# A change to a kernel

A Trainium2 kernel in raw Bass. Each change is traced through the code before it is run; then its result is given, and at the end why.

## The inputs

From the reference program:

~~~python
D_MODEL = 1024
BATCH = 1
SEQ = 256
DEPTH = 2
DEC_BATCH = 8
DEC_SEQ = 16
PAST_LEN = 256
CHUNK = 64
MIX_WIDTH = D_MODEL
CONV_CH = 512
CONV_K = 31
POOL_CH = MIX_WIDTH - CONV_CH
POOL_WINDOWS = (2, 4, 8, 16)
POOL_GROUPS = 4
POOL_GC = POOL_CH // POOL_GROUPS
POOL_HIST = 15
D_FF = 2816
N_EXPERTS = 8
TOP_K = 2
EXPERT_FF = 2816
N_DENSE = (DEPTH + 1) // 2
N_MOE = DEPTH // 2
EPS = 1e-6
kernel_name = 'hybrid_conv_pool_stream_step'
_drawn_inputs = setup_inputs
def setup_inputs(seed: int = 0) -> dict:
    key = jax.random.key(seed)
    ks = jax.random.split(key, 24)
    f32 = jnp.float32
    def nrm(k, shape, s):
        return s * jax.random.normal(k, shape, f32)
    return {
        'x_prompt': nrm(ks[0], (BATCH, SEQ, D_MODEL), 1.0),
        'x_sample': nrm(ks[1], (DEC_BATCH, DEC_SEQ, D_MODEL), 1.0),
        'state_conv': nrm(ks[2], (DEPTH, DEC_BATCH, CONV_K - 1, CONV_CH), 0.5),
        'state_pool': nrm(ks[3], (DEPTH, DEC_BATCH, POOL_HIST, POOL_CH), 1.0),
        'norm_mix': 1.0 + nrm(ks[4], (DEPTH, D_MODEL), 0.05),
        'w_in': nrm(ks[5], (DEPTH, D_MODEL, 2 * CONV_CH + POOL_CH), D_MODEL ** -0.5),
        'conv_w': nrm(ks[6], (DEPTH, CONV_K, CONV_CH), CONV_K ** -0.5),
        'conv_b': nrm(ks[7], (DEPTH, CONV_CH), 0.02),
        'conv_ln_g': 1.0 + nrm(ks[8], (DEPTH, CONV_CH), 0.05),
        'conv_ln_b': nrm(ks[9], (DEPTH, CONV_CH), 0.02),
        'pool_w': nrm(ks[10], (DEPTH, POOL_GROUPS, POOL_GC, POOL_GC), POOL_GC ** -0.5),
        'pool_scale': 1.0 + nrm(ks[11], (DEPTH, POOL_CH), 0.1),
        'w_out': nrm(ks[12], (DEPTH, MIX_WIDTH, D_MODEL), MIX_WIDTH ** -0.5),
        'norm_ffn': 1.0 + nrm(ks[13], (DEPTH, D_MODEL), 0.05),
        'dense_w_gate': nrm(ks[14], (N_DENSE, D_MODEL, D_FF), D_MODEL ** -0.5),
        'dense_w_up': nrm(ks[15], (N_DENSE, D_MODEL, D_FF), D_MODEL ** -0.5),
        'dense_w_down': nrm(ks[16], (N_DENSE, D_FF, D_MODEL), D_FF ** -0.5),
        'router_w': nrm(ks[17], (N_MOE, D_MODEL, N_EXPERTS), D_MODEL ** -0.5),
        'router_b': nrm(ks[18], (N_MOE, N_EXPERTS), 0.01),
        'moe_w_gate': nrm(ks[19], (N_MOE, N_EXPERTS, D_MODEL, EXPERT_FF), D_MODEL ** -0.5),
        'moe_w_up': nrm(ks[20], (N_MOE, N_EXPERTS, D_MODEL, EXPERT_FF), D_MODEL ** -0.5),
        'moe_w_down': nrm(ks[21], (N_MOE, N_EXPERTS, EXPERT_FF, D_MODEL), EXPERT_FF ** -0.5),
        'norm_final': 1.0 + nrm(ks[22], (D_MODEL,), 0.05),
    }
def setup_inputs(seed=0):
    import zlib
    import numpy as np
    out = dict(_drawn_inputs(seed))
    spreads = {}
    factors = {}
    for name, (base, spread) in spreads.items():
        noise = np.random.default_rng([zlib.crc32(name.encode()), seed]).standard_normal(out[name].shape)
        drawn = base * np.exp(spread * noise) if base else spread * noise
        out[name] = __import__('jax').numpy.asarray(drawn.astype(out[name].dtype))
    for name, factor in factors.items():
        out[name] = (out[name] * factor).astype(out[name].dtype)
    return out
~~~

## The kernel

This version passes the check below. Parts that the changes do not touch are left out, as marked.

~~~python
from contextlib import ExitStack
import numpy as np
import concourse.bass as bass
from concourse import mybir
F32 = mybir.dt.float32
F32R = mybir.dt.float32r
I32 = mybir.dt.int32
U32 = mybir.dt.uint32
ALU = mybir.AluOpType
ACT = mybir.ActivationFunctionType
AXX = mybir.AxisListType.X
P = 128
D = 1024
KD = D // P
SEQ = 256
NSEQ, DSEQ = 8, 16
TOK = SEQ + NSEQ * DSEQ
NTB = TOK // P
CH = 512
NCB = CH // P
TAPS = 31
CHIST = TAPS - 1
# ... lines 23 to 29 left out
TILE = 2048
CSEG = CHIST + DSEQ
CEXT = CHIST + SEQ + NSEQ * CSEG
PSEG = PHIST + DSEQ
PEXT = PHIST + SEQ + NSEQ * PSEG
WIN = TOK
C_CB, C_LG, C_LB, C_PS, C_NF, C_CW = 0, 8, 16, 24, 32, 40
NPRM = C_CW + LAYERS * TAPS * NCB
# ... lines 38 to 40 left out
A_BLK, B_BLK, P_BLK = [0, 1, 8, 9], [2, 3, 10, 11], [4, 5, 6, 7]
WOUT_TILES = [2, 3, 0, 1]
WOUT_SLOT = [0, 1, 4, 5]
STATES = [(True, 0, 4), (True, 4, 4), (True, 0, 0), (False, 0, 3), (False, 3, 3), (False, 6, 2), (False, 0, 0)]
NST, NPST = len(STATES), 3
ST_BANK = [5, 2, 5, 6, 7, 0, 1]
PST_BUF = [0, 1, 1]
Z_BANK = [6, 7, 0, 1]
TB_ORDER = [2, 0, 1]
# ... lines 50 to 56 stand in the diff
def state_stores(i):
# ... lines 58 to 64 stand in the diff
GEN_WOUT = [[1] * 4, [8, 8, 9, 8]]
GEN_DENSE = [2, 2, 1, 1, 2, 2]
DENSE_UNITS = NF * NTB
PAIRS = NE // 2
NX = 6
MOE_SLOT = [2, 3, 0, 1, 4, 5]
MOE_GEN = [9, 9, 8, 8, 10, 9]
MOE_ORDER = [(0, k) for k in ("g0", "g1", "u0", "u1")]
for _c in range(1, NX - 1):
    MOE_ORDER += [(_c, k) for k in ("g0", "g1", "u0", "u1")] + [(_c - 1, "d0"), (_c - 1, "d1")]
# ... lines 75 to 88 left out
def build(nc, a):
    ctx = ExitStack()
    with ctx:
        base = 16512
        at = {}
        def place(name, floats, dt=F32, offset=None, parts=P):
            o = at["next"] if offset is None else offset
            t = nc.alloc_sbuf_tensor_at(name, [parts, floats], dt, offset=base + o)
            if offset is None:
                at["next"] = (o + floats * 4 + 31) // 32 * 32
            at[name] = o
            return t
        def sem(name):
            return ctx.enter_context(nc.semaphore(name))
        at["next"] = 0
        raw = place("raw", 6 * TILE)
        w_hi = place("w_hi", 6 * TILE, F32R)
        w_lo = place("w_lo", 6 * TILE, F32R)
        x = place("x", NTB * D)
        a_hi = place("a_hi", KD * TOK, F32R)
        a_lo = place("a_lo", KD * TOK, F32R)
        e_floats = NCB * (CEXT + PEXT)
        ext = place("ext", e_floats)
        ident = place("ident", P)
        mean_w = place("mean_w", P)
        prm = place("prm", NPRM)
        rw = place("rw", KD * NE)
        cinv = place("cinv", 16)
        stat = place("stat", 12)
        mhalf = place("mhalf", 1)
        ssq = place("ssq", 2 * NTB)
        s0 = (at["next"] + 31) // 32 * 32
        hist = place("hist", 3 * CH, offset=s0)
        pool_w = place("pool_w", NCB * P, offset=s0)
        sgm = place("sgm", WIN, offset=s0 + 2048)
        win_a = place("win_a", 271, offset=s0 + 3584)
# ... lines 125 to 130 stand in the diff
        ft_hi = place("ft_hi", 2 * FT, F32R, offset=at["ext"] + D * 4)
        ft_lo = place("ft_lo", 2 * FT, F32R, offset=at["ext"] + D * 4 + 2048)
        silu = place("silu", FT, offset=s0 + 4096)
        act_b = place("act_b", FT, offset=s0 + 5120)
        assert base + s0 + 6144 <= 229344
        oh, ol = at["a_hi"], at["a_lo"]
        xt = place("xt", KD * TOK, offset=oh)
        xT_hi = [place(f"xT_hi{i}", D, F32R, offset=oh + 4096 * i) for i in range(2)]
        xT_lo = [place(f"xT_lo{i}", D, F32R, offset=ol + 4096 * i) for i in range(2)]
# ... lines 140 to 175 left out
        h = ext[:, 0:NTB * D]
        onehot = ext[:, NTB * D:NTB * D + NTB * P]
        iota = ext[:, NTB * D + NTB * P + D:NTB * D + NTB * P + D + P]
        gbc = ext[:, NTB * D + NTB * P:NTB * D + NTB * P + D]
        xbuf = ext[:, 0:D]
        ybuf = ext[:, D:2 * D]
        back = [ext[:, 2 * D:3 * D], xbuf]
        x_rows = nc.dram_tensor("x_rows", (NE * NTB * P, D), F32, kind="Internal").ap()
        y_rows = nc.dram_tensor("y_rows", (NE * P, D), F32, kind="Internal").ap()
        ps = ctx.enter_context(nc.psum_tensor("ps", [P, 8, 512], F32))
        def cext(c):
            return ext[:, c * CEXT:(c + 1) * CEXT]
        def pext(g):
            o = NCB * CEXT + g * PEXT
            return ext[:, o:o + PEXT]
        def c_sample(c, off, n):
            return cext(c)[:, CHIST + SEQ:].rearrange("p (s t) -> p s t", t=CSEG)[:, :, off:off + n]
        def p_sample(g, off, n):
# ... lines 194 to 209 stand in the diff
        def state_rows(i):
            pooled, _, n = STATES[i]
            rows, seg = (PHIST, PSEG) if pooled else (CHIST, CSEG)
            return rows + seg * max(n - 1, 0)
        def state_cols(i, c):
            pooled, s, n = STATES[i]
            e = pext(c) if pooled else cext(c)
            hist_n, seg = (PHIST, PSEG) if pooled else (CHIST, CSEG)
            o = SEQ if n == 0 else hist_n + SEQ + s * seg + DSEQ
            return e[:, o:o + state_rows(i)]
        S = {n: sem(n) for n in (
# ... lines 221 to 227 left out
            "conv_step conv_a_done diag_ready pe_conv_done y_ready "
            "y_turned ve_ready ln_rstd_ready shift_ready yn_ready yn_turned c_done c_hi c_lo "
            "poolw_loaded z_in z_done z_hi z_lo "
            "wout_used y_blk x_added "
# ... lines 232 to 243 left out
        def slot(t, i):
            return t[:, i * TILE:(i + 1) * TILE]
        def load(sp, s, uses, src, rows):
            if not isinstance(uses, int) or uses > 0:
                sp.wait_ge(lo_ready[s], uses)
            sp.dma_start(slot(raw, s).rearrange("p (k n) -> p k n", k=rows), src).then_inc(loaded[s], 16)
        def make_hi(act, s, uses):
            act.wait_ge(loaded[s], uses * 16 + 16)
            act.activation(slot(w_hi, s), slot(raw, s), ACT.Copy).then_inc(hi_ready[s], 1)
        def make_lo(dve, s, uses):
            dve.wait_ge(hi_ready[s], uses + 1)
            dve.tensor_tensor(slot(w_lo, s), slot(raw, s), slot(w_hi, s).bitcast(F32), ALU.subtract)\
# ... lines 256 to 258 left out
        def ht_view(t, tb, half):
            four = t[:, half * 4 * TOK:(half + 1) * 4 * TOK].rearrange("p (k t) -> p k t", t=TOK)
            return four[:, :, tb * P:(tb + 1) * P]
# ... lines 262 to 271 left out
        class Dense:
# ... lines 273 to 275 left out
            def at(self, k):
# ... lines 277 to 292 left out
        class Item:
# ... lines 294 to 298 left out
            def at(self, c, kind):
# ... lines 300 to 332 left out
        PRM_ROWS = [(c, a[name].rearrange("l (k p) -> (l k) p", p=P)) for c, name in (
            (C_CB, "conv_b"), (C_LG, "conv_ln_g"), (C_LB, "conv_ln_b"), (C_PS, "pool_scale"))]
# ... lines 335 to 340 left out
        def sp_tile(sp, f, kind, c, c_expr):
            load(sp, f.slot(kind, c), f.uses(kind, c), dense_src(kind, c_expr), 2 if kind == "d" else KD)
        def sp_expert_tile(sp, it, c, kind):
            k, i = it.at(c, kind), int(kind[1])
            s = MOE_SLOT[k % 6]
            sp.wait_ge(lo_ready[s], it.uses(k))
            if kind[0] == "x":
                both = slot(raw, s).rearrange("p (k m n) -> p k m n", k=4, m=2)
                sp.dma_start(both[:, :, 0], of_expert(gate_rows, it.e, i)[:, :, 5 * 512:]).then_inc(loaded[s], 16)
                sp.dma_start(both[:, :, 1], of_expert(up_rows, it.e, i)[:, :, 5 * 512:]).then_inc(loaded[s], 16)
            elif kind[0] == "d":
                sp.dma_start(slot(raw, s).rearrange("p (k n) -> p k n", k=2),
                             of_expert(down_rows, it.e, 2 * c + i)).then_inc(loaded[s], 16)
            else:
                rows = gate_rows if kind[0] == "g" else up_rows
                sp.dma_start(slot(raw, s).rearrange("p (k n) -> p k n", k=4),
                             of_expert(rows, it.e, i)[:, :, c * 512:(c + 1) * 512]).then_inc(loaded[s], 16)
        def sp_dense(sp, f):
            def tiles(g, l, shift, k):
                for kind, c in g.tiles(l):
                    if c + shift < NF:
                        sp_tile(sp, g, kind, c, k + c)
            for l in f.units_of(0, 3):
                tiles(f, l, 0, 0)
            with sp.Fori(0, 3) as k:
                for l in f.units_of(3, 2):
                    tiles(f.at(k), l, 0, 2 * k)
            for l in f.units_of(3, 2):
                tiles(f.at(3), l, 6, 6)
        def units_loop(eng, f, fn):
# ... lines 371 to 374 left out
            with eng.Fori(0, rounds) as k:
                for l in f.units_of(head, 2):
                    g = f.at(k)
                    g.step = 2 * k
                    fn(g, l, 0)
            for l in f.units_of(head, 2):
                fn(f.at(rounds), l, 2 * rounds)
        def wanted(kind, c, shift, end=NF):
            return c + shift < (end if kind == "d" else end + 1)
        MAIN = [Item(e, e, 0) for e in range(NE)]
        def fullest(eng):
            eng.wait_ge(S["cnt_ready"], 1)
            return eng.value_load(cnt_i[0:1, NE:NE + 1], min_val=0, max_val=TOK)
        def mixture(eng, item, before=None, after=None):
            largest = None
            for it in MAIN:
# ... lines 391 to 399 left out
        dense = Dense(0)
        def overflow(eng, body, largest, after):
# ... lines 402 to 405 left out
            with eng.If(largest > P):
                with eng.Fori(0, NE) as e:
                    n = eng.value_load(cnt_i[0:1, bass.ds(e, 1)], min_val=0, max_val=TOK)
# ... lines 409 to 415 left out
        def _(sp):
            def store(l, i):
                pooled, s0_, n = STATES[i]
                sp.wait_ge(S["st_copied"], NST * l + i + 1)
                rows, seg = (PHIST, PSEG) if pooled else (CHIST, CSEG)
# ... lines 421 to 423 left out
                src = stage_p[b] if pooled else stage_c[:, b * CH:(b + 1) * CH]
                done = f"stp_stored{b}" if pooled else "stc_stored"
                for j in range(max(n, 1)):
                    sp.dma_start(dst[s0_ + j], src[j * seg:j * seg + rows, :]).then_inc(S[done], 16)
            xp = a["x_prompt"][0].rearrange("(t p) d -> t p d", p=P)
            rows = [xp[0], xp[1], a["x_sample"].rearrange("s t d -> (s t) d")]
            for tb in TB_ORDER:
                sp.dma_start(x[:, tb * D:(tb + 1) * D], rows[tb]).then_inc(S[f"x_loaded{tb}"], 16)
                if tb == TB_ORDER[1]:
                    sp.dma_start(gbc, GAINS[0].to_broadcast([P, D])).then_inc(S["gain_loaded"], 16)
            for l in range(LAYERS):
                w = a["w_in"][l].rearrange("(k p) n -> p k n", p=P)
                for s, t in zip(WIN_SLOT[l], WIN_TILES):
                    if l == 0 and s == 0:
                        for m in range(2):
                            sp.dma_start(block_of(raw, 0, m), w[:, :, t * 256 + m * P:t * 256 + (m + 1) * P])\
                              .then_inc(loaded[0] if m else S["first_loaded"], 16)
                        for n in range(LAYERS):
                            sp.dma_start(prm_rows[0:TAPS * NCB, (1 + n) * P:(2 + n) * P],
                                         a["conv_w"][n].rearrange("j (c p) -> (j c) p", p=P))\
                              .then_inc(S["prm_loaded_sp"], 16)
                        continue
                    load(sp, s, GEN_WIN[l][s], w[:, :, t * 256:(t + 1) * 256], KD)
                w = a["w_out"][l].rearrange("(t k p) n -> t p k n", p=P, k=2)
                for s, t in enumerate(WOUT_TILES):
                    load(sp, WOUT_SLOT[s], GEN_WOUT[l][s], w[t], 2)
# ... lines 450 to 461 stand in the diff
                if it.done is None:
                    return
                sp.wait_ge(S["y_stored"], 16 * 2 * NTB)
                sp.wait_ge(S["x_turned"], 2 * it.n)
                sp.dma_start(xbuf, x_rows.rearrange("(b p) d -> b p d", p=P)[bass.ds(NTB * it.e + it.blk, 1)]
                             .rearrange("o p d -> (o p) d")).then_inc(S["x_again"], 16)
                for c, kind in MOE_ORDER:
                    sp_expert_tile(sp, it, c, kind)
            for e, c, kind in list(MOE_MAIN)[2:]:
                sp_expert_tile(sp, MAIN[e], c, kind)
            mixture(sp, item)
        def act_square(act, n, i):
# ... lines 474 to 476 left out
            elif n < 4:
                act.wait_ge(S["x_added"], 6 * (n - 1) + 2 * i + 2)
            act.activation(ext[:, tb * D:(tb + 1) * D], x[:, tb * D:(tb + 1) * D], ACT.Square,
# ... lines 480 to 521 left out
        def expert_hi(act, it, k):
# ... lines 523 to 526 left out
            act.activation(slot(w_hi, s), slot(raw, s), ACT.Copy).then_inc(hi_ready[s], 1)
        def expert_silu(act, it, c):
            act.wait_ge(S["tile_used"], it.used(it.at(c, "g1" if c < 5 else "x1")))
# ... lines 530 to 542 left out
        def expert_y(act, it):
            act.wait_ge(S["tile_used"], it.used(it.at(5, "d0")))
# ... lines 545 to 548 left out
        def expert_ye(act, it):
            for i in range(2):
                if i == 0:
                    act.wait_ge(S["ye_half"], it.n - LAST + 1)
                else:
                    act.wait_ge(S["tile_used"], it.used(it.at(5, "d0")))
                act.activation(ye_hi[i][:, :], ps[:, i, :], ACT.Copy).then_inc(S["ye_hi_ready"], 1)
        @block.scalar
        def _(act):
# ... lines 558 to 561 left out
            for l in range(LAYERS):
# ... lines 563 to 566 left out
                def first_hi(m):
                    act.wait_ge(loaded[0] if m else S["first_loaded"], 16)
                    act.activation(block_of(w_hi, 0, m), block_of(raw, 0, m), ACT.Copy)\
# ... lines 570 to 577 left out
                if l == 0:
                    make_hi(act, 1, GEN_WIN[l][1])
                    act.wait_ge(S["prm_turned"], 1)
                    act.activation(prm[:, :], ps[:, 6, 0:NPRM], ACT.Copy).then_inc(S["prm_ready"], 1)
# ... lines 582 to 584 left out
                for c in range(NCB):
                    act.wait_ge(S["hist_turned"], NCB * l + c + 1)
                    act.activation(c_sample(c, 0, CHIST), ps[:, 2 + c, 0:240].rearrange("p (s t) -> p s t", t=CHIST),
# ... lines 588 to 590 left out
                def sigmoid(c):
# ... lines 592 to 594 left out
                    act.activation(sgm[:, :], ps[:, WIN_BANK[B_BLK[c]], 0:TOK], ACT.Sigmoid)\
# ... lines 596 to 608 left out
                def diagonals(i, first, end):
                    c = 2 + i
                    for j in range(first, end):
                        col = C_CW + (l * TAPS + j) * NCB + c
                        act.activation(diag[i][:, j * P:(j + 1) * P], ident[:, :], ACT.Copy,
                                       scale=prm[:, col:col + 1]).then_inc(S["diag_ready"], 1)
# ... lines 615 to 617 left out
                for g in range(NCB):
                    bank = WIN_BANK[P_BLK[g]]
                    act.wait_ge(S["blk_done"], 12 * l + P_BLK[g] + 1)
                    act.activation(pext(g)[:, PHIST:PHIST + SEQ], ps[:, bank, 0:SEQ], ACT.Copy)\
                       .then_inc(S["p_done"], 1)
                    act.activation(p_sample(g, PHIST, DSEQ), streams(ps[:, bank, SEQ:TOK]), ACT.Copy)\
# ... lines 624 to 633 left out
                act.dma_start(pool_w[:, :].rearrange("p (g d) -> p g d", g=NCB),
                              a["pool_w"][l].rearrange("g c d -> c g d")).then_inc(S["poolw_loaded"], 16)
                def bias(c):
                    return prm[:, C_CB + 4 * l + c:C_CB + 4 * l + c + 1]
                def normalize(i):
                    tb = TB_ORDER[i]
                    act.wait_ge(S["shift_ready"], NTB * l + i + 1)
                    act.activation(y_all(i), ln_psum(i), ACT.Identity, scale=ln_rstd[:, tb:tb + 1],
                                   bias=ln_shift[:, tb:tb + 1]).then_inc(S["yn_ready"], 1)
                def gain_silu(i):
                    act.wait_ge(S["yn_turned"], NTB * l + i + 1)
                    for c in range(NCB):
                        ins = act.activation(y_sb(i, c), ps[:, LN_BANK[i], c * P:(c + 1) * P], ACT.Silu,
                                             scale=prm[:, C_LG + 4 * l + c:C_LG + 4 * l + c + 1],
                                             bias=prm[:, C_LB + 4 * l + c:C_LB + 4 * l + c + 1])
                    ins.then_inc(S["c_done"], 1)
                    act.wait_ge(S["c_done"], NTB * l + i + 1)
                    act.activation(ht_view(a_hi, TB_ORDER[i], 0), y_all(i), ACT.Copy).then_inc(S["c_hi"], 1)
                act.wait_ge(lo_ready[2], GEN_WIN[l][2] + 1)
                for i in range(NPST, NST):
                    rows, b = state_rows(i), i - NPST
                    act.wait_ge(S["st_turned"], NST * l + i + 1)
                    act.activation(stage_c[0:rows, b * CH:(b + 1) * CH], ps[0:rows, ST_BANK[i], 0:CH], ACT.Copy)\
                       .then_inc(S["st_copied"], 1)
                make_hi(act, WOUT_SLOT[2], GEN_WOUT[l][2])
# ... lines 659 to 666 stand in the diff
                    if g == 3:
                        normalize(0)
# ... lines 669 to 695 stand in the diff
                    act_square(act, n + 1, 2)
                    act_hT(act, n + 1, 1)
                    act_hT(act, n + 1, 2)
                else:
                    act_xT(act, 0)
                    act.wait_ge(S["wout_used"], 3)
                    expert_hi(act, MAIN[0], 2)
                    expert_hi(act, MAIN[0], 3)
                    act_square(act, n + 1, 1)
# ... lines 705 to 707 left out
                if l == 0:
                    act.wait_ge(S["wout_used"], 2)
                    units_loop(act, dense, lambda f, l, shift: act_unit(act, f, l, shift))
                    act_silu(act, dense, DENSE_UNITS - 1)
                    act_ft(act, dense, DENSE_UNITS - 1)
            first = MAIN[0]
            act.wait_ge(S["y_blk"], NTB * LAYERS)
# ... lines 715 to 718 left out
            def item(it):
                def ahead(c, kind):
                    k = it.at(c, kind) + 6
# ... lines 722 to 727 left out
                for c in range(NX):
                    if c:
                        expert_ft(act, it, c - 1)
                    elif it.follows:
                        expert_ft(act, MAIN[it.n - 1], 5)
                    if c < 5:
                        ahead(c, "g0")
                        ahead(c, "g1")
# ... lines 736 to 745 left out
                    elif it.follows:
                        before = MAIN[it.n - 1]
                        expert_hi(act, it, before.at(5, "d0") + 6)
                        expert_y(act, before)
                    if c == 1 and it.done is None and it.n == 0:
                        act.wait_ge(S["lg_ready"], 1)
                        for tb in range(NTB):
                            act.activation(gate[:, tb * NE:(tb + 1) * NE], lg[:, tb * NE:(tb + 1) * NE], ACT.Exp,
                                           bias=rmax[:, NTB + tb:NTB + tb + 1]).then_inc(S["exp_done"], 1)
# ... lines 755 to 792 left out
        def _(dve):
# ... lines 794 to 798 left out
            def mean_square(n, i):
                tb = TB_ORDER[i]
                dve.wait_ge(S["ssq_done"], NTB * n + i + 1)
                dve.tensor_scalar(stat[:, 3 + tb:4 + tb], stat[:, tb:tb + 1], 1.0 / D, EPS, ALU.mult, ALU.add)\
                   .then_inc(S["ms_ready"], 1)
            def norm_row(n, i):
# ... lines 805 to 810 left out
                dve.scalar_tensor_tensor(out=h[:, tb * D:(tb + 1) * D], in0=x[:, tb * D:(tb + 1) * D],
                                         scalar=stat[:, 6 + tb:7 + tb], in1=gbc, op0=ALU.mult, op1=ALU.mult)\
# ... lines 813 to 819 left out
            def gated(l, c):
# ... lines 821 to 824 left out
                dve.tensor_tensor(cext(c)[:, CHIST:CHIST + SEQ], ps[:, bank, 0:SEQ], sgm[:, 0:SEQ], ALU.mult)
                dve.tensor_tensor(c_sample(c, CHIST, DSEQ), streams(ps[:, bank, SEQ:TOK]), streams(sgm[:, SEQ:TOK]),
                                  ALU.mult).then_inc(S["gated"], 1)
            steps = [0]
            turn = {}
            def conv(l, *jobs):
                for t in range(max(end - first for _, _, first, end in jobs)):
                    for c, sample, first, end in jobs:
                        j = first + t
# ... lines 834 to 847 stand in the diff
                        ins.then_inc(S["conv_step"], 1)
                        steps[0] += 1
                        turn[c, sample] = steps[0]
            def moments(l, i):
                tb = TB_ORDER[i]
                dve.wait_ge(S["y_turned"], NTB * l + i + 1)
                link(dve.bn_stats(out=bn[:, 6 * tb:6 * tb + 6], in_=ps[:, LN_BANK[i], :]))
                link(dve.bn_aggr(out=mean_var[:, 2 * tb:2 * tb + 2], in_=bn[:, 6 * tb:6 * tb + 6]))
                dve.tensor_scalar(ln_ve[:, tb:tb + 1], mean_var[:, 2 * tb + 1:2 * tb + 2], EPS, None, ALU.add)\
                   .then_inc(S["ve_ready"], 1)
            def shift(l, i):
                tb = TB_ORDER[i]
                dve.wait_ge(S["ln_rstd_ready"], NTB * l + i + 1)
                dve.tensor_scalar(ln_shift[:, tb:tb + 1], mean_var[:, 2 * tb:2 * tb + 1], ln_rstd[:, tb:tb + 1], -1.0,
                                  ALU.mult, ALU.mult).then_inc(S["shift_ready"], 1)
            def c_low(l, i):
                tb = TB_ORDER[i]
                dve.wait_ge(S["c_hi"], NTB * l + i + 1)
                dve.tensor_tensor(ht_view(a_lo, tb, 0), y_all(i), ht_view(a_hi, tb, 0).bitcast(F32), ALU.subtract)\
                   .then_inc(S["c_lo"], 1)
            def tile_lo(f, kind, c):
                make_lo(dve, f.slot(kind, c), f.uses(kind, c))
            def act_mul(f, l):
# ... lines 871 to 873 left out
                dve.tensor_tensor(act_b[:, :], ps[:, f.bank(l), FT:2 * FT], silu[:, :], ALU.mult)\
# ... lines 875 to 893 left out
            def expert_act(it, c):
                dve.wait_ge(S["m_silu_done"], it.chunk(c))
                dve.wait_ge(S["tile_used"], it.used(it.at(c, "u1" if c < 5 else "x1")))
                up = ps[:, 5 + 2 * (c % 2), :] if c < 5 else ps[:, 4 + 2 * (c % 2), 256:512]
                dve.tensor_tensor(fact[:, 0:it.width(c)], up, fact[:, 0:it.width(c)], ALU.mult)\
# ... lines 899 to 919 left out
            def add_back(j):
# ... lines 921 to 925 left out
                dve.scalar_tensor_tensor(out=o, in0=back[j % 2], scalar=gate2[:, NTB * r + PLACE[tb]:NTB * r + PLACE[tb] + 1], in1=o,
                                         op0=ALU.mult, op1=ALU.add).then_inc(S["x_added"], 1)
            def add_expert(it):
                dve.wait_ge(S["x_added"], 6 * (it.n - LAST) + 24)
                for i in range(6):
# ... lines 931 to 933 left out
                    dve.scalar_tensor_tensor(out=o, in0=ps[:, 2 + i, :],
                                             scalar=gate[:, bass.ds(it.e + PLACE[tb] * NE, 1)], in1=o,
                                             op0=ALU.mult, op1=ALU.add).then_inc(S["x_added"], 1)
            def add_y(tb, bank):
                for dh in range(2):
                    o = x[:, tb * D + dh * 512:tb * D + dh * 512 + 512]
                    dve.tensor_tensor(o, o, ps[:, bank + dh, :], ALU.add).then_inc(S["x_added"], 1)
            dve.memset(mean_w[:, :], 1.0 / CH).then_inc(S["mean_w_ready"], 1)
            dve.memset(mhalf[:, :], -0.5).then_inc(S["mhalf_ready"], 1)
            for l in range(LAYERS):
                n = 2 * l
                if l == 0:
                    def first_lo(m):
                        dve.wait_ge(hi_ready[0] if m else S["first_hi"], 1)
                        dve.tensor_tensor(block_of(w_lo, 0, m), block_of(raw, 0, m), block_of(w_hi, 0, m).bitcast(F32),
# ... lines 949 to 964 left out
                else:
                    def add(i):
                        dve.wait_ge(S["down_done"], DENSE_UNITS - NTB + i + 1)
                        add_y(TB_ORDER[i], OUT_BANK[TB_ORDER[i]])
                    def add_down(i, dh):
# ... lines 970 to 974 left out
                        dve.tensor_tensor(o, o, ps[:, OUT_BANK[TB_ORDER[i]] + dh, :], ALU.add)\
                           .then_inc(S["x_added"], 1)
                    add(0)
                    ft_low(dense, DENSE_UNITS - 1)
# ... lines 979 to 999 left out
                dve.wait_ge(S["hist_ready"], 2 * NCB * (l + 1))
                conv(l, (0, True, 0, TAPS), (1, True, 0, TAPS), (0, False, 0, TAPS))
                dve.wait_ge(S["conv_step"], steps[0])
# ... lines 1003 to 1016 left out
                for g in range(NCB):
                    dve.wait_ge(S["z_hi"], 4 * l + g + 1)
                    o = (4 + g) * TOK
                    dve.scalar_tensor_tensor(out=a_lo[:, o:o + TOK], in0=ps[:, Z_BANK[g], 0:TOK],
                                             scalar=prm[:, C_PS + 4 * l + g:C_PS + 4 * l + g + 1],
                                             in1=a_hi[:, o:o + TOK].bitcast(F32), op0=ALU.mult,
# ... lines 1023 to 1028 left out
                def add(i):
                    dve.wait_ge(S["y_blk"], NTB * l + i + 1)
                    add_y(TB_ORDER[i], Y_BANK[TB_ORDER[i]])
                def early_lo(i):
                    if i == 0:
                        dve.wait_ge(S["pe_conv_done"], 2 * l + 2)
                    if l == 0:
                        tile_lo(dense, "gu"[i], 0)
                    else:
                        expert_lo(MAIN[0], i)
                n = 2 * l + 1
                add(0)
# ... lines 1041 to 1049 left out
                if l:
                    dve.wait_ge(S["rw_loaded"], 16)
                    g = prm[:, C_NF:C_NF + KD].unsqueeze(2).to_broadcast([P, KD, NE])
                    dve.tensor_tensor(rw[:, :].rearrange("p (k e) -> p k e", e=NE),
                                      rw_raw[:, :].rearrange("p (k e) -> p k e", e=NE), g, ALU.mult)\
                       .then_inc(S["rw_ready"], 1)
                early_lo(1)
                if l == 0:
                    dve_hT(n, 0)
                    add(1)
                    mean_square(n, 1)
                    norm_row(n, 1)
                    add(2)
# ... lines 1063 to 1066 left out
                    units_loop(dve, dense, dve_unit)
                    act_mul(dense, DENSE_UNITS - 1)
            def add_half(dh):
                o = x[:, TB_ORDER[2] * D + dh * 512:TB_ORDER[2] * D + dh * 512 + 512]
                dve.tensor_tensor(o, o, ps[:, Y_BANK[TB_ORDER[2]] + dh, :], ALU.add).then_inc(S["x_added"], 1)
            def route(place, i):
# ... lines 1073 to 1078 left out
                link(dve.scalar_tensor_tensor(out=own, in0=ps[:, LOGIT_BANK[i], 0:NE],
                                              scalar=stat[:, 6 + tb:7 + tb], in1=rb[:, :], op0=ALU.mult, op1=ALU.add))
# ... lines 1081 to 1084 left out
                link(dve.tensor_tensor(pair, pair, side[:, :], ALU.mult))
                link(dve.tensor_reduce(rank[:, i * NE:(i + 1) * NE],
                                       pair.rearrange("p (e j) -> p e j", j=2 * NE), AXX, ALU.add))
                dve.tensor_scalar(mask[:, i * NE:(i + 1) * NE], rank[:, i * NE:(i + 1) * NE], 2.0, None,
                                  ALU.is_lt).then_inc(S["mask_ready"], 1)
            def first_onehot(i):
                tb = TB_ORDER[i]
                return dve.tensor_scalar(onehot[:, tb * P:(tb + 1) * P], iota, post[:, i * NE:i * NE + 1],
                                         mask[:, i * NE:i * NE + 1], ALU.is_equal, ALU.mult)
            expert_lo(MAIN[0], 2)
            add(1)
# ... lines 1096 to 1099 left out
            expert_lo(MAIN[0], 3)
# ... lines 1101 to 1106 left out
            link(dve.tensor_scalar(post[:, 0:2 * NE], ps[:, 0, 0:2 * NE], float(CH), None, ALU.mult))
            first_onehot(0)
            first_onehot(1).then_inc(S["onehot_early"], 1)
            dve.wait_ge(S["y_blk"], NTB * LAYERS)
# ... lines 1111 to 1117 left out
            link(dve.tensor_scalar(post[:, 2 * NE:3 * NE], ps[:, 1, 0:NE], float(CH), None, ALU.mult))
            first_onehot(2).then_inc(S["onehot_ready"], 1)
            link(dve.tensor_scalar(cnt_f[:, 0:NE], ps[:, 1, NE:2 * NE], float(CH), None, ALU.mult))
            link(dve.tensor_reduce(cnt_f[:, NE:NE + 1], cnt_f[:, 0:NE], AXX, ALU.max))
            dve.tensor_copy(cnt_i[:, :], cnt_f[:, :]).then_inc(S["cnt_ready"], 1)
            link(dve.scalar_tensor_tensor(out=post[:, :], in0=post[:, :], scalar=1.0, in1=mask[:, 0:NTB * NE],
                                          op0=ALU.add, op1=ALU.mult))
# ... lines 1125 to 1129 left out
            dve.tensor_scalar(rmax[:, NTB:2 * NTB], rmax[:, 0:NTB], -1.0, None, ALU.mult).then_inc(S["lg_ready"], 1)
# ... lines 1131 to 1133 left out
            dve.tensor_tensor(xrow[:, :], posb[:, 0:n], e384[:, :], ALU.add)
            link(dve.tensor_tensor(yrow[:, :], posb[:, 0:n], e128[:, :], ALU.add))
            link(dve.scalar_tensor_tensor(out=yrow[:, :], in0=posb[:, 0:n], scalar=float(P), in1=yrow[:, :],
                                          op0=ALU.is_lt, op1=ALU.mult))
            for r in range(2):
                dve.scalar_tensor_tensor(out=picked[:, r * n:(r + 1) * n], in0=rank[:, :], scalar=float(r),
                                         in1=xrow[:, :], op0=ALU.is_equal, op1=ALU.mult)
                ins = dve.scalar_tensor_tensor(out=picked[:, (2 + r) * n:(3 + r) * n], in0=rank[:, :], scalar=float(r),
                                               in1=yrow[:, :], op0=ALU.is_equal, op1=ALU.mult)
            link(ins)
            link(dve.tensor_reduce(dest_f[:, :], picked[:, :].rearrange("p (t e) -> p t e", e=NE), AXX, ALU.add))
            link(dve.tensor_scalar(dest_f[:, 2 * NTB:], dest_f[:, 2 * NTB:], float(LAST * P), None, ALU.add))
            dve.tensor_copy(dest[:, :], dest_f[:, :]).then_inc(S["dest_ready"], 1)
            expert_lo(MAIN[0], 4)
            expert_lo(MAIN[0], 5)
            def gates():
                dve.wait_ge(S["exp_done"], NTB)
                link(dve.tensor_tensor(gate[:, :], gate[:, :], mask[:, 0:NTB * NE], ALU.mult))
                link(dve.tensor_reduce(rsum[:, 0:NTB], gate[:, :].rearrange("p (t e) -> p t e", e=NE), AXX, ALU.add))
                link(dve.reciprocal(rsum[:, NTB:2 * NTB], rsum[:, 0:NTB]))
                for tb in range(NTB):
                    ins = dve.tensor_scalar(gate[:, tb * NE:(tb + 1) * NE], gate[:, tb * NE:(tb + 1) * NE],
                                            rsum[:, NTB + tb:NTB + tb + 1], None, ALU.mult)
                link(ins)
                for r in range(2):
                    ins = dve.scalar_tensor_tensor(out=picked[:, r * n:(r + 1) * n], in0=rank[:, :], scalar=float(r),
                                                   in1=gate[:, :], op0=ALU.is_equal, op1=ALU.mult)
# ... lines 1161 to 1220 left out
            def norm_halves(n):
                for i in range(2 * NTB):
# ... lines 1223 to 1226 left out
                    dve.scalar_tensor_tensor(out=h[:, o:o + 512], in0=x[:, o:o + 512], scalar=stat[:, 6 + tb:7 + tb],
                                             in1=gbc[:, dh * 512:(dh + 1) * 512], op0=ALU.mult, op1=ALU.mult)\
# ... lines 1229 to 1241 left out
        def _(pe):
# ... lines 1243 to 1250 left out
            def blk(ap, i, width=TOK):
# ... lines 1252 to 1260 left out
            def logits(i, halves=(0, 1)):
                tb = TB_ORDER[i]
                for k in [k for k in range(KD) if k // 4 in halves]:
# ... lines 1264 to 1268 left out
                    o = (4 * xt_home(i, k // 4) + k % 4) * TOK + tb * P
# ... lines 1270 to 1273 left out
            def keep_warm(n, bank, s):
                for _ in range(n):
                    pe.matmul(ps[:, bank, :], w_hi[:, s * TILE:s * TILE + P], w_hi[:, s * TILE:s * TILE + 512],
# ... lines 1277 to 1281 left out
            def unit_gu(f, l, between=None):
                c, i = divmod(l, NTB)
                tb = TB_ORDER[i]
                if i == 0:
                    for kind in "gu":
# ... lines 1287 to 1291 left out
                def moving(w, k):
                    return w[:, s * TILE:(s + 2) * TILE].rearrange("p (g k n) -> p g k n", g=2, k=KD)[:, :, k, :]
                for k in range(KD):
                    if between and k == 3:
                        between()
                    o = k * TOK + tb * P
# ... lines 1298 to 1305 left out
            def unit_down(f, l, shift, halves=False):
# ... lines 1307 to 1317 left out
                for i, dh in order:
                    o = b * FT + i * P
                    m = s * TILE + i * D + dh * 512
# ... lines 1321 to 1333 left out
            def expert_in(it, c, kind):
                k, half = it.at(c, kind), int(kind[1])
# ... lines 1336 to 1338 left out
                for q in range(4):
                    o, m = (4 * half + q) * P, s * TILE + q * 512
# ... lines 1341 to 1349 left out
            def expert_out(it, c, kind):
                k, half = it.at(c, kind), int(kind[1])
# ... lines 1352 to 1359 left out
                for q, dh in steps:
                    o = (2 * half + q) * P
                    m = s * TILE + q * D + dh * 512
# ... lines 1363 to 1378 left out
            def pe_item(it):
# ... lines 1380 to 1385 left out
                for c in range(NX):
                    if c < 5:
                        expert_in(it, c, "g0")
# ... lines 1389 to 1392 left out
                        elif it.follows:
                            expert_turn(MAIN[it.n - 1], 5)
                        expert_in(it, c, "g1")
# ... lines 1396 to 1406 left out
                    elif it.follows:
                        expert_out(MAIN[it.n - 1], 5, "d0")
# ... lines 1409 to 1456 left out
            for l in range(LAYERS):
# ... lines 1458 to 1462 left out
                for i in range(NTB):
# ... lines 1464 to 1466 left out
                    elif i < 2:
# ... lines 1468 to 1470 left out
                def turn_prm():
# ... lines 1472 to 1475 left out
                    for i in range(LAYERS):
                        n = TAPS * NCB
# ... lines 1478 to 1480 left out
                def states(i):
                    for c in range(NCB):
# ... lines 1483 to 1485 left out
                for j in range(12):
# ... lines 1487 to 1489 left out
                    elif m == 0 or j == 1:
# ... lines 1491 to 1497 left out
                    for k in range(KD):
                        if j == 0 and k % 4 == 0:
                            pe.wait_ge(S["hT_lo"], 12 * l + (3 + l if k < 4 else 6))
                        o = s * TILE + k * 256 + m * P
                        ins = product(pe, ps[:, WIN_BANK[j], 0:TOK], w_hi[:, o:o + P], w_lo[:, o:o + P],
# ... lines 1503 to 1506 left out
                    if j == 1:
# ... lines 1508 to 1512 left out
                        for c in range(NCB):
# ... lines 1514 to 1517 left out
                    if j == 8:
                        pe.wait_ge(S["p_done"], 8 * (l + 1))
                        pe.wait_ge(S["hist_ready"], 2 * NCB * (l + 1))
# ... lines 1521 to 1524 left out
                        states(2)
                pe.wait_ge(S["st_copied"], NST * l + NPST)
                def conv_samples(i):
                    c = 2 + i
                    pe.wait_ge(S["gated"], 4 * l + c + 1)
                    for j in range(TAPS):
                        pe.wait_ge(S["diag_ready"], (2 * l + i) * TAPS + j + 1)
                        ins = pe.matmul(streams(ps[:, 3, c * P:(c + 1) * P]), diag[i][:, j * P:(j + 1) * P],
# ... lines 1533 to 1539 stand in the diff
                def turn_back(i):
                    pe.wait_ge(S["yn_ready"], NTB * l + i + 1)
                    for c in range(NCB):
                        ins = pe.transpose(ps[:, LN_BANK[i], c * P:(c + 1) * P], y_sb(i, c), ident[:, :])
                    ins.then_inc(S["yn_turned"], 1)
                def w_out(i, part, tiles=(0, 1), halves=(0, 1)):
                    tb = TB_ORDER[i]
                    for s in tiles:
                        s += 2 * part
                        pe.wait_ge(lo_ready[WOUT_SLOT[s]], GEN_WOUT[l][s] + 1)
                        for q in range(2):
                            e = 2 * WOUT_TILES[s] + q
                            for dh in halves:
                                o, m = e * TOK + tb * P, WOUT_SLOT[s] * TILE + q * D + dh * 512
# ... lines 1554 to 1557 left out
                pe.wait_ge(S["hist_ready"], 2 * NCB * (l + 1))
# ... lines 1559 to 1565 left out
                def mix(g):
                    pe.wait_ge(S["st_copied"], NST * l + NPST + g + 1)
                    pe.wait_ge(S["z_in"], 4 * l + g + 1)
                    pe.matmul(ps[:, Z_BANK[g], 0:SEQ], pool_w[:, g * P:(g + 1) * P],
                              pext(g)[:, PHIST:PHIST + SEQ], start=True, stop=True)
                    pe.matmul(streams(ps[:, Z_BANK[g], SEQ:TOK]), pool_w[:, g * P:(g + 1) * P],
                              p_sample(g, PHIST, DSEQ), start=True, stop=True).then_inc(S["z_done"], 1)
                def warm_mixers(n):
                    w = w_hi[:, WOUT_SLOT[0] * TILE:WOUT_SLOT[0] * TILE + 256]
# ... lines 1575 to 1585 left out
                for g in range(NCB):
# ... lines 1587 to 1589 left out
                pe.wait_ge(S["c_lo"], NTB * l + 1)
                w_out(0, 1).then_inc(S["y_blk"], 1)
# ... lines 1592 to 1597 left out
                if l == 0:
                    pe_hT(2 * l + 1, 0)
                    pe.wait_ge(S["c_lo"], NTB * l + 2)
                    w_out(1, 1).then_inc(S["y_blk"], 1)
                else:
                    pe_xT(0)
                    pe.wait_ge(S["c_lo"], NTB * l + 2)
# ... lines 1605 to 1607 left out
                    w_out(1, 1, (1,)).then_inc(S["y_blk"], 1)
                    pe.wait_ge(S["c_lo"], NTB * l + 3)
# ... lines 1610 to 1616 left out
                    w_out(2, 1, (1,), (1,)).then_inc(S["y_blk"], 1)
# ... lines 1618 to 1624 left out
                if l == 0:
                    pe.wait_ge(S["c_lo"], NTB * l + 3)
                    w_out(2, 1).then_inc(S["y_blk"], 1)
                    pe.wait_ge(S["y_blk"], NTB * (l + 1))
# ... lines 1629 to 1636 left out
                    units_loop(pe, dense, dense_unit)
                    unit_turn(dense, DENSE_UNITS - 1)
                    unit_down(dense, DENSE_UNITS - 2, 0, True)
                    unit_down(dense, DENSE_UNITS - 1, 0, True)
# ... lines 1641 to 1643 left out
        def _(pool):
# ... lines 1645 to 1649 left out
            def rsqrt(out, src, width, ready, n, done):
                pool.wait_ge(S[ready], n)
                pool.tensor_tensor(out, src, mhalf[:, 0:1].to_broadcast([P, width]), ALU.pow).then_inc(S[done], 1)
# ... lines 1653 to 1670 left out
            for l in range(LAYERS):
# ... lines 1672 to 1679 left out
                pool.memset(ext[:, 0:NCB * CEXT].rearrange("p (c t) -> p c t", t=CEXT)[:, :, 0:CHIST], 0.0)\
                    .then_inc(S["ext_zeroed"], 1)
                pool.memset(ext[:, NCB * CEXT:].rearrange("p (c t) -> p c t", t=PEXT)[:, :, 0:PHIST], 0.0)\
# ... lines 1683 to 1689 left out
                pool.wait_ge(S["hist_ready"], 2 * NCB * (l + 1))
# ... lines 1691 to 1693 left out
                for g in range(NCB):
                    w = 2 << g
                    for prompt in (True, False):
                        if prompt:
                            e = pext(g)[:, 0:PHIST + SEQ]
                            bufs = [win_a[:, 0:271], win_b[:, 0:271]]
                            sl = lambda ap, lo, hi: ap[:, lo:hi]
                            n = PHIST + SEQ
                        else:
                            e = pext(g)[:, PHIST + SEQ:].rearrange("p (s t) -> p s t", t=PSEG)
# ... lines 1704 to 1706 left out
                        src, k = e, 1
                        for step in range(g + 1):
                            dst = bufs[step % 2]
                            link(pool.tensor_tensor(sl(dst, 2 * k - 1, n), sl(src, 2 * k - 1, n),
                                                    sl(src, k - 1, n - k), ALU.add))
                            src, k = dst, 2 * k
                        m = bufs[(g + 1) % 2]
                        link(pool.tensor_scalar(sl(m, PHIST, n), sl(src, PHIST, n), 1.0 / w, None, ALU.mult))
                        if prompt:
                            link(pool.tensor_tensor(m[:, PHIST:PHIST + w - 1], src[:, PHIST:PHIST + w - 1],
                                                    cinv[:, 0:w - 1], ALU.mult))
# ... lines 1718 to 1727 left out
                pool.wait_ge(S["c_lo"], NTB * l + 1)
# ... lines 1729 to 1791 left out
_OUTS = [("y_prompt", (1, SEQ, D)), ("y_sample", (NSEQ, DSEQ, D)), ("new_conv_prompt", (LAYERS, 1, CHIST, CH)),
         ("new_pool_prompt", (LAYERS, 1, PHIST, CH)), ("new_conv_sample", (LAYERS, NSEQ, CHIST, CH)),
# ... lines 1794 to 1823 left out
~~~

## The check

Each version is built for the chip and then run in the instruction-level simulator with its race detector on. The run must end, and the outputs must be finite and agree with the reference within bounds. A version can fail by a data race, a semaphore race, a deadlock, NaN or inf, wrong values, a read of memory that it has not written, or a refusal by the build. The simulator fills memory that was never written with NaN and refuses most reads of bytes that still belong to an earlier tile. The race detector takes semaphore waits and drains, with what follows from them, as order. Queue order serves between TensorE's matmuls and transposes, except in the row-tile case below; on another engine it does not order a compute instruction's write after an earlier compute instruction's read, whatever the distance. It also counts as data races, when nothing orders them, two engines on one PSUM bank and 32-partition quadrant, reads included; two matmuls from different row tiles of one tiling mode into one bank and quadrant; and two Pool instructions in which different Q7 cores both read or both write the same 16 partitions, the cores being counted from each operand's start partition. A wait on an engine's compute instruction covers its earlier compute instructions. Most reads of SBUF or PSUM bytes last written under another tensor's name are refused, padding included.

## Change 1, to the kernel above

~~~diff
--- before.py
+++ after.py
@@ -50,7 +50,6 @@
 OUT_BANK = [2, 4, 0]
 Y_BANK = [6, 4, 0]
 LN_BANK = [3, 2, 3]
-LN_ROWS = 1024
 LOGIT_ORDER = [0, 1, 2]
 LOGIT_BANK = [0, 6, 7]
 PLACE = [TB_ORDER.index(tb) for tb in range(NTB)]
@@ -58,7 +57,6 @@
     return max(STATES[i][2], 1)
 CST_STORES = sum(max(n, 1) for pooled, _, n in STATES if not pooled)
 CONV_STEPS = 2 * TAPS + NCB * TAPS
-PAIR_STEPS = CONV_STEPS - 4
 def pst_stores(b):
     return sum(state_stores(i) for i in range(NPST) if PST_BUF[i] == b)
 GEN_WIN = [[0] * 6, [7, 7, 7, 7, 8, 7]]
@@ -125,6 +123,7 @@
         win_b = place("win_b", 271, offset=s0 + 4704)
         stage_p = [place("stage_p0", CH, offset=s0 + 3584), place("stage_p1", CH, offset=s0)]
         stage_c = place("stage_c", 4 * CH, offset=at["raw"] + 2 * TILE * 4)
+        acc = place("acc", NCB * TOK, offset=at["raw"] + 3 * TILE * 4)
         prm_rows = place("prm_rows", 3 * P, offset=at["w_lo"] + 5 * TILE * 4)
         diag = [place("diag2", 32 * P, offset=at["w_hi"] + 2 * TILE * 4),
                 place("diag3", 32 * P, offset=at["w_lo"] + 2 * TILE * 4)]
@@ -194,16 +193,16 @@
             return pext(g)[:, PHIST + SEQ:].rearrange("p (s t) -> p s t", t=PSEG)[:, :, off:off + n]
         def streams(ap):
             return ap.rearrange("p (s t) -> p s t", t=DSEQ)
+        def acc_sample(c):
+            return acc[:, c * P:(c + 1) * P]
+        def acc_prompt(c):
+            return acc[:, NCB * P + c * SEQ:NCB * P + (c + 1) * SEQ]
         def y_sb(i, c):
-            if i == 0:
-                return cext(c)[:, CHIST + SEQ:CHIST + SEQ + P]
-            o = LN_ROWS + c * SEQ + (i - 1) * P
-            return ext[:, o:o + P]
+            return acc_sample(c) if i == 0 else acc_prompt(c)[:, (i - 1) * P:i * P]
         def y_all(i):
             if i == 0:
-                four = ext[:, 0:NCB * CEXT].rearrange("p (c t) -> p c t", t=CEXT)
-                return four[:, :, CHIST + SEQ:CHIST + SEQ + P]
-            four = ext[:, LN_ROWS:LN_ROWS + NCB * SEQ].rearrange("p (c t) -> p c t", t=SEQ)
+                return acc[:, 0:NCB * P].rearrange("p (c t) -> p c t", t=P)
+            four = acc[:, NCB * P:].rearrange("p (c t) -> p c t", t=SEQ)
             return four[:, :, (i - 1) * P:i * P]
         def ln_psum(i):
             return ps[:, LN_BANK[i], :].rearrange("p (c t) -> p c t", t=P)
@@ -450,12 +449,13 @@
                 for i in range(NST):
                     store(l, i)
                 sp.wait_ge(S["stc_stored"], 16 * CST_STORES * (l + 1))
-                if l == 0:
-                    for kind in "gu":
-                        sp_tile(sp, dense, kind, 0, 0)
-                else:
-                    for kind in ("g0", "g1"):
-                        sp_expert_tile(sp, MAIN[0], 0, kind)
+                for i in range(2):
+                    if i:
+                        sp.wait_ge(S["c_lo"], NTB * (l + 1))
+                    if l == 0:
+                        sp_tile(sp, dense, "gu"[i], 0, 0)
+                    else:
+                        sp_expert_tile(sp, MAIN[0], 0, f"g{i}")
                 if l == 0:
                     sp_dense(sp, dense)
             def item(it):
@@ -659,8 +659,8 @@
                 make_hi(act, WOUT_SLOT[3], GEN_WOUT[l][3])
                 act.wait_ge(S["conv_a_done"], l + 1)
                 act.wait_ge(S["pe_conv_done"], 2 * l + 2)
-                for c in range(NCB):
-                    ins = act.activation(y_sb(0, c), ps[:, 3, c * P:(c + 1) * P], ACT.Identity, bias=bias(c))
+                for c in range(2, NCB):
+                    ins = act.activation(acc_sample(c), ps[:, 3, c * P:(c + 1) * P], ACT.Identity, bias=bias(c))
                 ins.then_inc(S["y_ready"], 1)
                 for g in range(NCB):
                     act.wait_ge(S["z_done"], 4 * l + g + 1)
@@ -669,27 +669,18 @@
                     act.activation(a_hi[:, (4 + g) * TOK:(5 + g) * TOK], ps[:, Z_BANK[g], 0:TOK], ACT.Copy,
                                    scale=prm[:, C_PS + 4 * l + g:C_PS + 4 * l + g + 1]).then_inc(S["z_hi"], 1)
                 gain_silu(0)
-                for i in range(2):
+                def early_hi(i):
                     if l == 0:
                         act_ffn_tile(act, dense, "gu"[i], 0)
                     else:
                         expert_hi(act, MAIN[0], i)
-                act.wait_ge(S["y_blk"], NTB * l + 1)
-                act.activation(ext[:, LN_ROWS:LN_ROWS + SEQ], ps[:, 4, 0:SEQ], ACT.Identity, bias=bias(0))
-                def prompt_y(c):
-                    o = LN_ROWS + c * SEQ
-                    src = ps[:, 5, 0:SEQ] if c == 3 else ps[:, 2, (c - 1) * SEQ:c * SEQ]
-                    return act.activation(ext[:, o:o + SEQ], src, ACT.Identity, bias=bias(c))
-                act.wait_ge(S["conv_step"], CONV_STEPS * l + PAIR_STEPS)
-                prompt_y(1)
-                prompt_y(2)
-                act.wait_ge(S["conv_step"], CONV_STEPS * (l + 1))
-                prompt_y(3).then_inc(S["y_ready"], 1)
+                early_hi(0)
                 act_square(act, n + 1, 0)
                 normalize(1)
                 normalize(2)
                 gain_silu(1)
                 gain_silu(2)
+                early_hi(1)
                 if l == 0:
                     act_hT(act, n + 1, 0)
                     act_square(act, n + 1, 1)
@@ -834,14 +825,14 @@
                         if j >= end:
                             continue
                         if sample:
-                            o, src = streams(ps[:, 3, c * P:(c + 1) * P]), c_sample(c, j, DSEQ)
+                            o, src = streams(acc_sample(c)), c_sample(c, j, DSEQ)
                         else:
-                            o = (ps[:, 4, 0:SEQ], ps[:, 2, 0:SEQ], ps[:, 2, SEQ:2 * SEQ], ps[:, 5, 0:SEQ])[c]
-                            src = cext(c)[:, j:j + SEQ]
+                            o, src = acc_prompt(c), cext(c)[:, j:j + SEQ]
                         col = C_CW + (l * TAPS + j) * NCB + c
                         w = prm[:, col:col + 1]
                         if j == 0:
-                            ins = dve.tensor_scalar(o, src, w, None, ALU.mult)
+                            ins = dve.tensor_scalar(o, src, w, prm[:, C_CB + 4 * l + c:C_CB + 4 * l + c + 1],
+                                                    ALU.mult, ALU.add)
                         else:
                             dve.wait_ge(S["conv_step"], turn[c, sample])
                             ins = dve.scalar_tensor_tensor(out=o, in0=src, scalar=w, in1=o, op0=ALU.mult, op1=ALU.add)
@@ -1533,7 +1524,10 @@
                                         c_sample(c, j, DSEQ), start=j == 0, stop=j == TAPS - 1)
                     ins.then_inc(S["pe_conv_done"], 1)
                 def turn_y(i):
-                    pe.wait_ge(S["y_ready"], 2 * l + min(i, 1) + 1)
+                    if i == 0:
+                        pe.wait_ge(S["y_ready"], l + 1)
+                    elif i == 1:
+                        pe.wait_ge(S["conv_step"], CONV_STEPS * (l + 1))
                     for c in range(NCB):
                         ins = pe.transpose(ps[:, LN_BANK[i], c * P:(c + 1) * P], y_sb(i, c), ident[:, :])
                     ins.then_inc(S["y_turned"], 1)
~~~

### Trace

1. The hunks, in order.
   - `LN_ROWS` and `PAIR_STEPS` go.
   - `acc`, 4·384 = 1536 floats, is placed at raw slot 3.
   - `y_sb`/`y_all` move from `ext` to `acc`.
   - SP loads the first tile into raw slot 2 as before; the second now waits `c_lo` ≥ 3(l+1).
   - ACT adds bias only for c = 2, 3 from bank 3.
   - ACT loses its `y_blk` wait, both `conv_step` waits, the prompt copies and the second `y_ready`; `early_hi(1)` moves behind `gain_silu(2)`.
   - DVE convolves into `acc` instead of banks 2 to 5, with bias at j = 0.
   - PE `turn_y(0)` waits `y_ready` ≥ l+1; `turn_y(1)` waits `conv_step` ≥ 186(l+1).

2. Space. A raw slot is 8192 bytes. `stage_c` is 2048 floats, exactly slot 2. `acc` takes 6144 bytes of slot 3 and stays inside `raw`. `diag` lies in `w_hi`/`w_lo`, so it does not meet `acc`. `WOUT_SLOT = [0, 1, 4, 5]`, so no w_out tile enters slot 3. Nothing collides by address except the w_in tile before and the first FFN or expert tile after.

3. Does the w_in tile in raw slot 3 end before `acc` is written? Its readers are ACT `make_hi` and DVE `make_lo`, which waits `hi_ready`. DVE queue order does not order its own write after that read, so a wait is needed that follows `lo_ready[3]`. PE waits for low parts before using a tile, and `gated` needs finished blocks: `gated(3)` uses blocks 9 and 11, the end of twelve. A wait on block 11 follows every tile's low part. Whether `gated(3)` precedes the first `conv` lies in the left-out lines just above it. This is not shown as a fault, but it remains a risk.

4. DVE operands. `tensor_scalar(o, src, w, prm[...], ALU.mult, ALU.add)` has two fp32 `[P,1]` scalars of one dtype, which the Trainium skill requires of two pointer scalars. Both lie in `prm`, whose weights DVE already reads. Trip j = 0 writes all 128 or 256 columns under the name `acc`; j = 1 to 30 read it after `wait_ge(S["conv_step"], turn[c, sample])`. For c = 2, 3 ACT writes the sample columns. Every byte of `acc` is written under that name before it is read.

5. `turn_y(0)`. It reads samples 0 and 1 from DVE and 2 and 3 from ACT. ACT waits `conv_a_done` ≥ l+1 before its writes; the old ACT read the DVE sample results after that same wait, so the increment covers them. `y_ready` now rises once per layer: 1 at l = 0, 2 at l = 1, matching l+1. Bank 3 is read by ACT before that increment, so the transpose into bank 3 is ordered.

6. `turn_y(1)`. Steps are 2·31 + 4·31 = 186 per layer, equal to `CONV_STEPS`. At l = 0 the wait is 186 and at l = 1 it is 372, so all prompt columns are finished. `turn_y(2)` follows on PE.

7. Does losing the second `y_ready` expose bank 3? `turn_y(2)` writes bank 3, which `gain_silu(0)` read. In the old code the second `y_ready` followed ACT's `y_blk` wait, so `turn_y(1)` must stand after `w_out(0, 1)` on PE or the old program would hang. Before that is `pe.wait_ge(S["c_lo"], NTB * l + 1)`, and `c_lo` follows `c_hi`, which follows `c_done`. That closes it. Bank 2 no longer holds convolution sums; its earlier pooled state is behind `st_copied`.

8. The removed ACT waits guarded writes into `ext`. The prompt copies at `LN_ROWS` are gone, but `act_square(n+1, 0)` remains, with tb = 2, and writes `ext[2048:3072]`. CEXT is 654, so `cext(3)` is 1962 to 2616 and is overwritten. Can DVE still be reading it? ACT waits `x_added` ≥ 6(n-1)+2: 2 at l = 0, 14 at l = 1. These values come from `add(0)` on DVE, and a wait on that instruction covers DVE's earlier ones. If the prompt convolution of c = 3 stands before `add(0)` in the DVE code, this closes. The visible `conv` call does not include c = 3; its call is in omitted lines, either before the `add` definition or among those after `add(0)`.

9. That needs a harder look. The old conv waits after `y_blk` suggest that the tail of the convolution ran after `c_low(0)`. The tail fits before `add(0)`, while PE runs `w_out(0, 1)`. After `add(0)` stands room for the row-2 norm, the moments, the shifts and the two later `c_low`. Placement before is likelier, but it is not printed. The same holds for `norm_row(n, 0)`, which waits behind ACT's square.

10. Reuse of raw slot 3. The third `c_lo` of the layer follows DVE's last read of `y_all`, `c_hi` follows ACT's, and `yn_turned` follows PE's. So `sp.wait_ge(S["c_lo"], NTB * (l + 1))` orders the DMA after every use of `acc`. It writes all 2048 floats of the slot under `raw`.

11. Does that wait make a cycle? ACT `early_hi(1)` waits for the load, behind `gain_silu(2)`, so `c_hi` 3 is already issued. DVE `early_lo(1)` waits for that high part, so `c_low(l, 2)` must stand earlier on DVE. At l = 0 the printed order after `early_lo(1)` is `dve_hT`, `add(1)`, `mean_square`, `norm_row`, `add(2)`. `add(2)` needs `w_out(2, 1)`, which waits `c_lo` 3. No `c_low` stands in between, so it must be before `early_lo(1)`. The layer-1 path shares those lines unless they branch. `early_lo(0)` waits only for slot 2, loaded before the new wait. No cycle appears.

12. In-place writes. `normalize(i)` writes `y_all(i)` after `shift_ready`, hence after moments and `y_turned`, so PE has read those columns. `gain_silu(i)` writes after `yn_turned`. `normalize(0)` touches sample columns while DVE may convolve prompt columns, which are disjoint.

13. Weighing. The risky new accesses are DVE's first write of `acc` over the w_in tile and `act_square` over `cext(3)`. The second is closed by the `x_added` wait if the convolution precedes `add(0)`; the first by a block-done wait if `gated(3)` precedes `conv`. The slot-3 reload closes on the `c_lo` wait, and the counts agree. No certain fault appears, so a pass is forecast; if it fails, a data race at one of those two places comes first.

Verdict before the run: it passes the check (chance of passing: 71 in 100).

### Result

The version passed the check.

## Why change 1 passed

A near version deadlocked:

~~~text
DeadlockException: Deadlock detected!
simulate(): machine quiescent with 58 timeline(s) still parked — deadlock:
  core 0 I-1351: parked on SemWait { wait: SyncWait { sync_type: semaphore, id: 222, ant_name: Some("loaded3"), wait_mode: sem_ge_imm, wait_value: Some(32), wait_reg: None }, receive_overhead_ns: 8 }
  core 0 I-13940: parked on SemWait { wait: SyncWait { sync_type: semaphore, id: 118, ant_name: Some("ms_ready"), wait_mode: sem_ge_imm, wait_value: Some(4), wait_reg: None }, receive_overhead_ns: 35 }
[cut]
~~~

From that version to this one:

~~~diff
--- before.py
+++ after.py
@@ -670,9 +670,10 @@
                                    scale=prm[:, C_PS + 4 * l + g:C_PS + 4 * l + g + 1]).then_inc(S["z_hi"], 1)
                 gain_silu(0)
-                for i in range(2):
+                def early_hi(i):
                     if l == 0:
                         act_ffn_tile(act, dense, "gu"[i], 0)
                     else:
                         expert_hi(act, MAIN[0], i)
+                early_hi(0)
                 act_square(act, n + 1, 0)
                 normalize(1)
@@ -680,4 +681,5 @@
                 gain_silu(1)
                 gain_silu(2)
+                early_hi(1)
                 if l == 0:
                     act_hT(act, n + 1, 0)
~~~

The fragile place is the reload of raw slot 3, where `acc` now lies. SP holds that load with `sp.wait_ge(S["c_lo"], NTB * (l + 1))`, 3 at l = 0. `c_lo` reaches 3 only after ACT has run `gain_silu(1)` and `gain_silu(2)`, since `c_low` waits `c_hi`. ACT must therefore not wait for that load before them. `early_hi(1)` after `gain_silu(2)` keeps this order, and `early_hi(0)` needs only slot 2, which SP loads before the wait.

The near version ran both tiles in `for i in range(2):` straight after `gain_silu(0)`. Its message shows a wait for `loaded3` ≥ 32, which is `uses * 16 + 16` with one earlier use, so layer 0's second dense tile. ACT is the likely waiter: it cannot reach the calls that raise `c_hi`, for which `c_low` waits, and SP cannot load. The other parked wait, `ms_ready` ≥ 4, fits: the fourth `mean_square` needs `act_square(act, n + 1, 0)`, which stands behind that loop on ACT.

The deciding rule comes from the code: an engine's queue must not wait for a load that a later instruction of the same queue releases. In the kernel before the change the same loop was safe because SP loaded both tiles with no `c_lo` wait.

On a chip. No chip run of this version is shown, and a pass in the simulator leaves that open.

The trace in hindsight. The forecast was right. Step 11 decided it, by seeing that ACT's wait for the slot-3 load, in `early_hi(1)`, stands "behind `gain_silu(2)`". One statement there is false: "`early_lo(0)` waits only for slot 2". The code also has `dve.wait_ge(S["pe_conv_done"], 2 * l + 2)` when `i == 0`; it makes no cycle.

Steps 3 and 9 rested on left-out lines, and step 9's placement of the last convolution was a guess. The pass settles both doubts in the simulator: the detector found no race at DVE's first write of `acc` or at `act_square` over `cext(3)`. The final weighing named those two places rather than the wait that the near version broke.

To carry over. When a load gains a wait because its buffer now holds other data, follow each consumer's queue and check that everything needed to raise that semaphore stands before the consumer's wait for the load.
